# A change to a kernel

A Trainium2 kernel in raw Bass. Each change is traced through the code before it is run; then its result is given, and at the end why.

## The inputs

From the reference program:

~~~python
D_MODEL = 1024
BATCH = 1
SEQ = 256
DEPTH = 2
HEAD_DIM = 64
A_HEADS = 8
A_KV = 2
B_HEADS = 8
B_KV = 2
C_HEADS = 16
D_FF = 2816
GRID_W = 64
Q_BLOCK = 128
WINDOW = 128
NA_KH = 8
NA_KW = 16
ROPE_THETA = 10000.0
EPS = 1e-6
EVEN_IN = (A_HEADS + 2 * A_KV + B_HEADS + 2 * B_KV) * HEAD_DIM
EVEN_OUT = (A_HEADS + B_HEADS) * HEAD_DIM
ODD_IN = 3 * C_HEADS * HEAD_DIM
ODD_OUT = C_HEADS * HEAD_DIM
NEG_INF = -1e30
DEPTH_2 = 1
N_META = 16
BLK = 128
META_BLK = BLK
MLA_HEADS = 6
MLA_Q_RANK = 256
MLA_KV_RANK = 128
MLA_NOPE = 64
MLA_ROPE = 32
MLA_V = 64
DIFF_HEADS = 4
DIFF_QK = 32
DIFF_V = 2 * DIFF_QK
SWA_HEADS = 6
SWA_KV_HEADS = 2
SWA_HD = 64
REL_BUCKETS = 32
REL_MAX_DIST = 128
N_BIAS_HEADS = DIFF_HEADS + SWA_HEADS
D_FF_2 = -(-(8 * D_MODEL) // (3 * 256)) * 256
NEG_INF_2 = -1e30
D_IN = sum(IN_WIDTHS)
IN_OFFSETS = tuple(sum(IN_WIDTHS[:i + 1]) for i in range(len(IN_WIDTHS) - 1))
D_MIX = MLA_HEADS * MLA_V + DIFF_HEADS * DIFF_V + SWA_HEADS * SWA_HD
def setup_inputs(seed=0):
    out = dict(first_inputs(seed))
    for name, value in second_inputs(seed + 1).items():
        if name != "x":
            out[name + "_2"] = value
    return out
def setup_inputs(seed=0):
    import zlib
    import numpy as np
    out = dict(_drawn_inputs(seed))
    spreads = {}
    factors = {'a_q_norm': 5.744,
     'a_k_norm': 6.304,
     'b_sink': 8.0,
     'c_rel_bias': 2.761,
     'attn_norm_2': 3.943,
     'mla_q_norm_2': 8.0,
     'mla_kv_norm_2': 8.0,
     'diff_lambda_2': 64.0,
     'diff_subln_2': 39.177,
     'swa_sinks_2': 43.236,
     'ffn_norm_2': 4.041,
     'final_norm_2': 8.119}
    for name, (base, spread) in spreads.items():
        noise = np.random.default_rng([zlib.crc32(name.encode()), seed]).standard_normal(out[name].shape)
        drawn = base * np.exp(spread * noise) if base else spread * noise
        out[name] = __import__('jax').numpy.asarray(drawn.astype(out[name].dtype))
    for name, factor in factors.items():
        out[name] = (out[name] * factor).astype(out[name].dtype)
    return out
~~~

## The kernel

This version passes the check below. Parts that the changes do not touch are left out, as marked.

~~~python
import math
from contextlib import ExitStack
import numpy as np
import concourse.bass as bass
from concourse import mybir
F32 = mybir.dt.float32
F32R = mybir.dt.float32r
ACT = mybir.ActivationFunctionType
ALU = mybir.AluOpType
AX = mybir.AxisListType
P = 128
D = 1024
SEQ = 256
TT = SEQ // P
# ... lines 15 to 21 left out
HD = 64
GRID_W = 64
ROWS = SEQ // GRID_W
KH, KW = 8, 16
META = 16
KEYS2 = SEQ + META
KEY_AT = (0, P + META)
META_AT = P
SEEN = (P + META, KEYS2)
# ... lines 31 to 33 left out
N_BIAS = 10
REACH = KEYS2 - 1
NB_DIST = REACH + SEQ + 1
# ... lines 37 to 44 left out
SWA_ORDER = [0, 5, 4, 1, 2, 3]
# ... lines 46 to 51 left out
S_DK, S_DV, S_SK, S_SV, S_CQ, S_CKV, S_KR, S_KRR, S_TMP1, S_TMP2, S_V, S_DO = (
    0, 256, 512, 640, 768, 1024, 1152, 1184, 1312, 1344, 1376, 1760)
WORK = 3872
# ... lines 55 to 59 left out
DIFF_H, DQK = 4, 32
SWA_H = 6
LAM_INIT = 0.8 - 0.6 * math.exp(-0.3 * 0)
# ... lines 63 to 89 left out
        "ident": np.eye(P), "cos1": tiles(c1), "sin1": tiles(s1),
# ... lines 91 to 125 left out
    def __init__(self, u, q, k, base, rows, bias=None, mask=None, sink=None, t=None, v=None,
                 out=None, diff=None, rot=None):
        self.u, self.q, self.k, self.base, self.rows = u, q, k, base, rows
        self.bias, self.mask, self.sink, self.t, self.v, self.out, self.diff, self.rot = bias, mask, sink, t, v, out, diff, rot
def make_units():
    u = t = b = 0
    even, odd, second = [], [], []
# ... lines 133 to 149 left out
        at = [h in z for z in SWA_PAIRS].index(True)
# ... lines 151 to 157 left out
EVEN_U, ODD_U, SECOND_U = make_units()
LAST_OF_BIAS = {x.bias: x.u for x in ODD_U + SECOND_U if x.bias is not None}
N_BT = 4
N_PB = 4
ALL_UNITS = EVEN_U + ODD_U + SECOND_U
SECOND_PAIRS = [SECOND_U[i:i + 2] for i in range(0, len(SECOND_U), 2)]
# ... lines 164 to 178 left out
def out_bank(un):
    return BANK_NO[chunk_of(un)] % 2
# ... lines 181 to 186 left out
def diff_bank(pair):
    return 2 + BANK_NO["turned", pair] % 2
# ... lines 189 to 198 left out
def build(nc, a, out):
    ctx = ExitStack()
    with ctx:
        def sb(name, shape, dt=F32):
            return ctx.enter_context(nc.sbuf_tensor("sb_" + name, shape, dt))
        def sem(name):
            return ctx.enter_context(nc.semaphore(name))
# ... lines 206 to 213 left out
        work = sb("work", [P, TT, WORK])
# ... lines 215 to 221 left out
        small = sb("small", [P, 640])
        ones = sb("ones", [P, P])[:, :]
# ... lines 224 to 231 left out
        head_gain = sb("head_gain", [P, 2 * HD])
# ... lines 233 to 237 left out
        dist_dram = nc.dram_tensor("dist_dram", [N_BIAS, 2, NB_DIST], F32, kind="Internal").ap()
        near_dram = nc.dram_tensor("near_dram", [16, GRID_W, 2 * ROWS - 1, GRID_W], F32, kind="Internal").ap()
        far_dram = nc.dram_tensor("far_dram", [N_BIAS, SEQ, KEYS2], F32, kind="Internal").ap()
        gu = ctx.enter_context(nc.psum_tensor("gu", [P, 2, 2, 512], F32))
# ... lines 242 to 247 left out
        ident = const_of("ident")
# ... lines 249 to 267 left out
        gain_meta = kt[0:META, 6:10, :].rearrange("p a c -> p (a c)")[:, 0:D]
        def out_pair(kind, pair):
            at = OUT_ORDER[kind].index(pair)
            if at < 3:
                return hid_t[:, at, :, :].rearrange("p s c -> p (s c)")
            if at < 5:
                return out_t[:, at - 3, :]
# ... lines 275 to 280 stand in the diff
            c = 4 * un.out[0] + un.out[1]
            return hrstd[:, c:c + 4:2] if un.out[1] == 0 else hrstd[:, c:c + 3:2]
        def mixed(kind, b):
# ... lines 284 to 289 left out
        sq_sum, mean_sq, rstd = small[:, 0:24], small[:, 24:48], small[:, 48:72]
        hsum, hmean, hrstd = small[:, 72:104], small[:, 104:136], small[:, 136:168]
        neg_max, p_sum, e_sink, p_rcp = (
            small[:, c:c + TT * N_PB].rearrange("p (b t) -> p b t", b=N_PB) for c in range(460, 460 + 4 * TT * N_PB, TT * N_PB))
        sinks, neg_sinks = small[:, 184:198], small[:, 200:214]
        lam_e, lam = small[:, 216:218], small[:, 218:219]
        lam_s = small[:, 220:222]
        minus_half = small[:, 222:223]
        last_means = small[:, 214:216]
        meta_prob = small[:, 512:640].rearrange("p (b h t c) -> p b h t c", b=2, h=2, t=TT)
        lam_in = small[:, 224:352]
        lam_prod = small[:, 352:416]
# ... lines 302 to 308 stand in the diff
        bias_loaded = [sem(f"bias_loaded{i}") for i in range(N_BT)]
        x_loaded, consts_loaded, stored, dist_stored = sem("x_loaded"), sem("consts_loaded"), sem("stored"), sem("dist_stored")
        hi_done, lo_done, block_used = sem("hi_done"), sem("lo_done"), sem("block_used")
        squares, pool_step, rstd_ready, xn_ready = sem("squares"), sem("pool_step"), sem("rstd_ready"), sem("xn_ready")
        x_turned, h_hi, h_split, x_updated = sem("x_turned"), sem("h_hi"), sem("h_split"), sem("x_updated")
        inner_squares, inner_added = sem("inner_squares"), sem("inner_added")
        row_squares = sem("row_squares")
        sums_added, sums_made, mean_ready = sem("sums_added"), sem("sums_made"), sem("mean_ready")
        last_squares, last_gained, low_ready, high_ready, low_stored = (
# ... lines 318 to 324 stand in the diff
        half_copied, gu_summed, tanh_done, gated_ready = sem("half_copied"), sem("gu_summed"), sem("tanh_done"), sem("gated_ready")
        hidden_ready, hidden_hi, hidden_split = sem("hidden_ready"), sem("hidden_hi"), sem("hidden_split")
        y_first, dve_step, y_bank = sem("y_first"), sem("dve_step"), sem("y_bank")
        proj_ready, head_sums, head_rstd, prep_done = sem("proj_ready"), sem("head_sums"), sem("head_rstd"), sem("prep_done")
        meta_ready, job_done, job_copied = sem("meta_ready"), sem("job_done"), sem("job_copied")
        meta_exchanged = sem("meta_exchanged")
        scores_ready, max_ready, exp_ready = sem("scores_ready"), sem("max_ready"), sem("exp_ready")
        probs_ready, probs_turned, probs_t_ready = sem("probs_ready"), sem("probs_turned"), sem("probs_t_ready")
        pv_done, out_hi, out_split = sem("pv_done"), sem("out_hi"), sem("out_split")
        last_gain_loaded = sem("last_gain_loaded")
        q_table_loaded, even_row_made, even_row_copied = sem("q_table_loaded"), sem("even_row_made"), sem("even_row_copied")
        raw_copied, swapped, q_half, q_ready = sem("raw_copied"), sem("swapped"), sem("q_half"), sem("q_ready")
        keys_squared = sem("keys_squared")
# ... lines 338 to 344 stand in the diff
        latent_copied, latent_loaded = sem("latent_copied"), sem("latent_loaded")
        NORMS = [0, 1, 2, 3, 4, 5, 7, 8]
        INDEX = {j: i for i, j in enumerate(NORMS)}
# ... lines 348 to 372 left out
        NORM_OF = {"even": 1, "odd": 4, "second": 7}
        BLOCKS_BEFORE = {1: FIRST[1], 2: FIRST[3], 3: FIRST[4], 4: FIRST[5], 5: FIRST[7], 6: FIRST[8], 7: FIRST[10]}
        def wcol(t, c, w=P):
            return work[:, t, c:c + w]
        def latent_bank(step):
            return step % 2
# ... lines 379 to 385 stand in the diff
            def load(n, slot, src, width):
                if not isinstance(n, int) or n >= RING:
                    sp.wait_ge(lo_done, n - RING + 1)
                dst = w_raw[:, slot, 0:width[0] * width[1]].rearrange("p (k c) -> p k c", k=width[0])
                sp.dma_start(dst, src).then_inc(loaded[slot], 16)
            def ffn_loads(n0, gate, up, down):
# ... lines 392 to 397 left out
                def rows(n, slot, f):
                    src = down[bass.ds(f * P, P), :].rearrange("p (k c) -> p k c", k=1)
# ... lines 400 to 402 left out
                first = 0
                if n0 == 0:
# ... lines 405 to 408 left out
                    first = 1
# ... lines 410 to 477 left out
        def _(pool):
            steps = [0]
            def chain(ins):
                steps[0] += 1
                ins.then_inc(pool_step, 1)
                pool.wait_ge(pool_step, steps[0])
# ... lines 484 to 562 left out
            def axial_keys():
                pool.wait_ge(tables_ready, 1)
                pool.wait_ge(prep_done, 1)
                pool.wait_ge(proj_ready, 2)
                pool.wait_ge(head_rstd, 1)
                parts = lambda z: z.rearrange("p (h a c) -> p h a c", h=2, a=2)
                for t in range(TT):
# ... lines 570 to 577 left out
                    rs = hrstd[:, 16 + 2 * t:18 + 2 * t][:, :, None].broadcast_to([P, 2, HD])
# ... lines 579 to 582 left out
            def query_scales():
# ... lines 584 to 586 left out
                for pair in range(4):
                    pool.wait_ge(head_sums, 2 + pair)
# ... lines 589 to 594 left out
                    nc.gpsimd.tensor_tensor(per_token(hrstd), per_token(hmean), both(r_scale), ALU.mult).then_inc(head_rstd, 1)
            def expand_biases():
# ... lines 597 to 599 left out
                for at, key, n in ((KEY_AT[0], 0, P), (KEY_AT[1], P, P), (META_AT, -META, META)):
                    table_at = 0 if at == META_AT else NB_DIST
                    src = bass.AP(dist_dram.tensor, table_at + REACH + key, [[2 * NB_DIST, N_BIAS], [-1, SEQ], [1, n]])
                    pool.dma_start(far_dram[:, :, at:at + n], src).then_inc(expanded, 16)
            def near_table():
                pool.wait_ge(x_updated, 4 * INDEX[2] + 4)
                n_rows = 2 * ROWS - 1
                for r in range(n_rows):
                    src = bass.AP(a["c_rel_bias"].tensor, (KH - ROWS + r) * 31 + KW - 1, [[15 * 31, 16], [-1, GRID_W], [1, GRID_W]])
                    pool.dma_start(near_dram[:, :, r, :], src).then_inc(near_gathered, 16)
                pool.wait_ge(near_gathered, 16 * n_rows)
                halves_of = [near_rows[GRID_W * i:GRID_W * (i + 1)].rearrange("p h r c -> p h (r c)") for i in range(2)]
                for g in range(2):
# ... lines 613 to 620 left out
                    for r in range(0, 4 * n_rows, 2):
                        nc.gpsimd.tensor_tensor(rows[:, r:r + 2], rows[:, r:r + 2], mask, ALU.add).then_inc(near_masked, 1)
# ... lines 623 to 625 left out
            def query_tables():
                pool.wait_ge(x_turned, 4)
                pool.wait_ge(row_squares, TT)
# ... lines 629 to 635 stand in the diff
                for dst, src in [(meta_x[0:META, :], a["meta_tokens_2"]), (onehot[:, 0:NB_DIST], a["onehot"][:, 0:NB_DIST]),
                                 (far_mask, a["onehot"][0:N_BIAS, NB_DIST:]), (onehot[:, NB_DIST:], a["rel_bias_2"])]:
                    pool.dma_start(dst, src).then_inc(consts_loaded, 16)
                g = a["mla_q_norm_2"][0].rearrange("(k z c) -> k z c", c=1, z=P)
                for dst, src in [(cq_gain_col[:, 0:1], g[0]), (cq_gain_col[:, 1:2], g[1]),
                                 (ckv_gain_col, a["mla_kv_norm_2"][0].rearrange("(z c) -> z c", c=1))]:
                    pool.dma_start(dst, src).then_inc(consts_loaded, 16)
                g = a["a_q_norm"][0].rearrange("(z c) -> z c", c=1)
                for head in range(2):
                    pool.dma_start(q_gain_col[HD * head:HD * head + HD, :], g).then_inc(consts_loaded, 16)
# ... lines 646 to 651 stand in the diff
                sina = table("sina").rearrange("p t (a c) -> p t a c", a=2)
                for i, g in ((0, k_gain),):
                    nc.gpsimd.tensor_tensor(axial[:, 2 * i], table("cosa"), g[:, None, :].broadcast_to([P, TT, HD]), ALU.mult)
# ... lines 655 to 660 left out
                ins.then_inc(tables_ready, 1)
            def load_biases(b0, n):
                pool.wait_ge(expanded, 16 * 3)
                pool.wait_ge(near_stored, 64)
                for b in range(b0, b0 + n):
                    if b >= N_BT:
                        pool.wait_ge(max_ready, LAST_OF_BIAS[b - N_BT] + 1)
                    for i in range(2):
                        if b < 16:
                            dst = bias_t[GRID_W * i:GRID_W * (i + 1), b % N_BT, :, 0:SEQ]
                            src = bass.AP(near_dram.tensor, (b * GRID_W * (2 * ROWS - 1) + ROWS - 1 - i) * GRID_W,
                                          [[(2 * ROWS - 1) * GRID_W, GRID_W], [-2 * GRID_W, TT], [1, SEQ]])
                        else:
                            dst = bias_t[:, b % N_BT, i, 0:SEEN[i]]
                            head = b - 16 if b < 16 + DIFF_H else DIFF_H + SWA_ORDER[b - 16 - DIFF_H]
                            src = far_dram[head, i * P:(i + 1) * P, 0:SEEN[i]]
                        pool.dma_start(dst, src).then_inc(bias_loaded[b % N_BT], 16)
            nc.gpsimd.memset(minus_half, -0.5)
            nc.gpsimd.memset(ones, 1.0).then_inc(ones_set, 1)
# ... lines 680 to 715 left out
            pool.dma_start(gain_last, a["final_norm_2"][None, :].broadcast_to([P, D])).then_inc(last_gain_loaded, 16)
# ... lines 717 to 722 left out
        def _(act):
            def split_hi(n, slot, loads, w=BLK, first=False):
# ... lines 725 to 727 left out
                nc.scalar.activation(w_hi[:, slot, 0:w], w_raw[:, slot, 0:w], ACT.Copy).then_inc(hi_done, 1)
# ... lines 729 to 773 left out
            def meta_to_hi():
                act.wait_ge(meta_turned, 1)
                src = y[:, 2, 0:KT * META].rearrange("p (k c) -> p k c", k=KT)
# ... lines 777 to 799 left out
            def hidden_to_hi(tile, n_free, b, h=None):
# ... lines 801 to 803 left out
                nc.scalar.activation(hid_t[:, b if h is None else h, 0, :], hidden[:, b, :], ACT.Copy).then_inc(hidden_hi, 1)
            def ffn(n0, tile0):
# ... lines 806 to 809 left out
                nc.scalar.activation(rstd_row, y[:, 0, 0:SEQ], ACT.Copy).then_inc(row_copied, 1)
# ... lines 811 to 849 left out
            def exp(un):
# ... lines 851 to 853 left out
                if plain:
                    act.wait_ge(head_rstd, 2 + un.out[0])
# ... lines 856 to 868 left out
            def copy_probs(un):
                act.wait_ge(probs_turned, un.t + 1)
                if un.u >= SECOND_U[0].u:
                    first = un if un.diff or un.t % 2 == 0 else ALL_UNITS[un.u - 1]
                    act.wait_ge(pv_done, first.t)
                elif un.t >= 2:
                    act.wait_ge(pv_done, un.t - 1)
                w = SEQ + P if un.diff else 2 * SEQ
                ins = nc.scalar.activation(prob_t[:, un.t % 2, 0:w], y[:, turn_bank(un), 0:w], ACT.Copy)
                if un.diff:
                    ins = nc.scalar.activation(prob_t[0:META, un.t % 2, 2 * SEQ:], y[0:META, 1 - turn_bank(un), 0:SEQ], ACT.Copy)
                ins.then_inc(probs_t_ready, 1)
            def finish_unit(un):
# ... lines 882 to 889 stand in the diff
            def odd_attention(n):
                for j in range(-2, PAIRS):
                    if j >= 1:
# ... lines 893 to 909 left out
            def latent_copy(step):
                act.wait_ge(latent_made, step + 1)
                bank = gu[:, latent_bank(step), 1, :]
# ... lines 913 to 934 left out
            def second_mix(n0):
# ... lines 936 to 951 left out
                nc.scalar.activation(row6, y[:, 0, SEQ:2 * SEQ], ACT.Copy).then_inc(rows_copied, 1)
                split(5)
                for c in range(2):
                    act.wait_ge(k_turned, c + 1)
                    nc.scalar.activation(kt[:, c, :], y[:, 2 + c, 0:KEYS2], ACT.Copy).then_inc(k_copied, 1)
# ... lines 957 to 960 left out
                for j, pair in enumerate(SECOND_PAIRS):
# ... lines 962 to 979 left out
                    if j == 3:
                        act.wait_ge(k_turned, 3)
                        nc.scalar.activation(kt[:, 2, :], gu[:, 1, 1, 0:KEYS2], ACT.Copy).then_inc(k_copied, 1)
# ... lines 983 to 987 left out
                        split(15)
                    if pair[0].diff:
# ... lines 990 to 1002 stand in the diff
                            for t in range(TT):
                                ins = nc.scalar.activation(to[:, t * w:(t + 1) * w], wcol(t, c0, w), ACT.Square, accum_out=hsum[:, s0 + t:s0 + t + 1])
                            ins.then_inc(head_sums, 1)
                        act.wait_ge(meta_ready, 3)
                        nc.scalar.activation(mwork[0:MROWS, M_SQ:M_SQ + P], mwork[0:MROWS, M_CKV:M_CKV + P], ACT.Square,
                                             accum_out=hsum[0:MROWS, 4:5]).then_inc(head_sums, 1)
# ... lines 1009 to 1016 left out
            def even_mix(n0):
# ... lines 1018 to 1028 left out
                nc.scalar.activation(row6, y[:, 0, 0:SEQ], ACT.Copy).then_inc(even_row_copied, 1)
# ... lines 1030 to 1047 left out
                def keys(i):
# ... lines 1049 to 1051 left out
                    nc.scalar.activation(kt[:, at:at + 2, 0:SEQ], gu[:, 1, 1, :].rearrange("p (a c) -> p a c", a=2), ACT.Copy).then_inc(job_copied, 1)
# ... lines 1053 to 1131 left out
        def _(dve):
            steps = [0]
            def chain(ins):
                steps[0] += 1
                ins.then_inc(dve_step, 1)
                dve.wait_ge(dve_step, steps[0])
# ... lines 1138 to 1153 left out
            def to_x(version, b, scale):
# ... lines 1155 to 1157 left out
                else:
# ... lines 1159 to 1162 left out
                    src = mixed({2: "even", 5: "odd", 7: "second"}.get(version, "ffn"), b)
# ... lines 1164 to 1229 left out
            def meta_to_lo():
                dve.wait_ge(meta_hi, 1)
                src = y[:, 2, 0:KT * META].rearrange("p (k c) -> p k c", k=KT)
# ... lines 1233 to 1323 left out
            def heads_of(c0, n, w=HD):
                return work[:, :, c0:c0 + n * w].rearrange("p t (h c) -> p t h c", c=w)
# ... lines 1326 to 1403 left out
            def turn_rot(i):
# ... lines 1405 to 1407 left out
                tmp = mwork[0:rows, M_ROT:M_ROT + 2 * SEQ]
                chain(nc.vector.scalar_tensor_tensor(out=tmp, in0=gu[0:rows, latent_bank(step), 1, :], scalar=QK ** -0.5,
                                                     in1=rot_table[0:rows, :], op0=ALU.mult, op1=ALU.mult))
                nc.vector.tensor_tensor(qt[0:rows, 8 + i, :], tmp[:, 0:SEQ], tmp[:, SEQ:], ALU.add).then_inc(rot_copied, 1)
            def copy_second_probs(j):
                first, un = SECOND_PAIRS[j]
# ... lines 1414 to 1416 left out
                dve.wait_ge(pv_done, first.t)
                nc.vector.tensor_copy(prob_t[:, un.t % 2, 0:2 * SEQ], y[:, turn_bank(un), :]).then_inc(probs_t_ready, 1)
            def second_mix(n0):
                def split(m):
                    split_any(n0 + AHEAD + m)
                def add_metas(i):
                    parts = [[(1, M_DK, 512, y[:, 1, :])], [(2, M_CKV, 96, gu[:, 0, 1, 416:512]), (3, M_CKV + 96, 64, gu[:, 1, 1, 416:480])],
                             [(4, M_SK, 256, gu[:, 0, 1, 0:256])]][i]
                    for done, c0, w, src in parts:
                        dve.wait_ge(meta_exchanged, done)
                        z = mwork[0:MROWS, c0:c0 + w]
                        nc.vector.tensor_tensor(z, src[0:MROWS, :], z, ALU.add).then_inc(meta_ready, 1)
# ... lines 1429 to 1445 left out
                for j in range(len(SECOND_PAIRS)):
# ... lines 1447 to 1454 left out
                    if j == 3:
                        chunk_out(3, n0)
# ... lines 1457 to 1463 stand in the diff
                    if j not in COPY_BETWEEN:
                        copy_second_probs(j)
                    if j == 4:
# ... lines 1467 to 1473 stand in the diff
                        chunk_out(4, n0)
                    if j + 1 < len(SECOND_PAIRS):
                        for un in SECOND_PAIRS[j + 1]:
                            normalise(un)
                    if j < 3:
# ... lines 1479 to 1495 stand in the diff
                if un.u >= N_PB and ALL_UNITS[un.u - N_PB].diff and not ALL_UNITS[un.u - N_PB].diff[1]:
                    dve.wait_ge(probs_ready, ALL_UNITS[un.u - N_PB + 1].t + 1)
                src = gu[:, un.u % 2, 0, :]
                if un.bias is None and not un.mask:
                    chain(nc.vector.tensor_reduce(neg_max[:, b, :], src.rearrange("p (t c) -> p t c", t=TT), AX.X, ALU.max, negate=True))
                    dve.wait_ge(head_rstd, 2 + un.out[0])
                    nc.vector.tensor_tensor(neg_max[:, b, :], neg_max[:, b, :], query_scale(un), ALU.mult).then_inc(max_ready, 1)
                    return
                if un.bias is not None:
                    dve.wait_ge(bias_loaded[un.bias % N_BT], 32 * (un.bias // N_BT + 1))
                    added = bias_t[:, un.bias % N_BT, :, :]
                else:
                    added = table(un.mask)
                for t in range(TT):
                    w = width_of(un, t)
                    ins = nc.vector.tensor_tensor_reduce(out=prob[:, b, t, 0:w], in0=src[:, score_cols(un, t)], in1=added[:, t, 0:w], scale=1.0, scalar=-3e38,
                                                         op0=ALU.add, op1=ALU.max, accum_out=neg_max[:, b, t:t + 1])
                chain(ins)
                if un.sink is not None:
                    ins = nc.vector.tensor_scalar(neg_max[:, b, :], neg_max[:, b, :], -1.0, neg_sinks[:, un.sink:un.sink + 1], ALU.mult, ALU.min)
                else:
                    ins = nc.vector.tensor_scalar(neg_max[:, b, :], neg_max[:, b, :], -1.0, None, ALU.mult)
                ins.then_inc(max_ready, 1)
# ... lines 1519 to 1551 left out
            def odd_attention(n0, n):
                dve.wait_ge(odd_row_copied, 1)
                for j in range(-2, PAIRS):
# ... lines 1555 to 1567 left out
                    if j < PAIRS - 2:
                        to_heads(2 * j + 5, n0)
                        split_any(n + 1)
# ... lines 1571 to 1602 stand in the diff
                dve.wait_ge(dist_done, 1)
                for c0, c1, bank in ((0, 512, 3), (512, NB_DIST, 1)):
                    nc.vector.tensor_copy(dist_bias[:, 0, c0:c1], y[0:N_BIAS, bank, 0:c1 - c0])
                    ins = nc.vector.tensor_tensor(dist_bias[:, 1, c0:c1], y[0:N_BIAS, bank, 0:c1 - c0], far_mask[:, c0:c1], ALU.add)
# ... lines 1607 to 1662 left out
        def _(pe):
# ... lines 1664 to 1666 left out
            def first_transposes():
                pe.wait_ge(ident_loaded, 16)
                pe.wait_ge(gain_rows_loaded, 16)
                nc.tensor.transpose(gu[:, 1, 1, 0:2 * KT], gain_rows[0:2 * KT, :], ident[0:2 * KT, 0:2 * KT]).then_inc(gain_turned, 1)
# ... lines 1671 to 1941 left out
            def second_chunk(c, n0):
# ... lines 1943 to 1945 left out
                if c == 1:
                    pe.wait_ge(proj_ready, MIX["second"][4] + 1)
                if c == 2:
                    pe.wait_ge(proj_ready, MIX["second"][4] + 3)
# ... lines 1950 to 1953 left out
                for k in range(KT):
                    cols = slice(k * P, (k + 1) * P)
# ... lines 1956 to 1958 left out
                                               start=(k == 0 and i == 0), stop=(k == KT - 1 and i == 2))
                ins.then_inc(block_used, 1)
            def second_keys(dst, c0, m0):
# ... lines 1962 to 1967 stand in the diff
                    pe.wait_ge(k_copied, 2)
                    pe.wait_ge(chunk_ready, 1 + j // 2)
# ... lines 1970 to 1972 left out
                else:
                    pe.wait_ge(latent_copied, j - 1)
                    pe.wait_ge(rot_copied, 1 + (j == 9))
                for un in pair:
                    pe.wait_ge(max_ready, un.u - 1)
                for t in range(TT):
                    for un in pair:
                        rows = slice(un.base, un.base + un.rows)
                        ins = nc.tensor.matmul(gu[:, un.u % 2, 0, score_cols(un, t)], qt[rows, un.q, t * P:(t + 1) * P],
# ... lines 1982 to 1987 stand in the diff
                            rows = slice(un.rot[1], un.rot[1] + ROT)
                            ins = nc.tensor.matmul(gu[:, un.u % 2, 0, score_cols(un, t)], qt[rows, un.rot[0], t * P:(t + 1) * P],
                                                   kt[rows, 6, 0:SEEN[t]], start=False, stop=True, skip_group_check=True)
                            if t == TT - 1:
                                ins.then_inc(scores_ready, 1)
            def second_turn(j):
                units = [un for un in SECOND_PAIRS[j] if un.t is not None]
# ... lines 1995 to 1999 left out
                for t in range(TT):
                    if units[0].diff:
                        src = prob[:, units[0].u % N_PB, t, META_AT:META_AT + META]
                        dst = y[0:META, 1 - turn_bank(units[0]), t * P:(t + 1) * P]
                    else:
                        both = meta_prob[:, META_PROB[units[0].u], :, :, :].rearrange("p h t c -> p (h t c)")
                        src = both[:, t * META:(t + 3) * META]
# ... lines 2007 to 2009 left out
            def second_values(j):
                units = [un for un in SECOND_PAIRS[j] if un.t is not None]
                if j >= 7:
                    pe.wait_ge(latent_copied, len(LATENT_COPIES))
                for un in units:
                    for s_, v_ in bank_waits[un.t]:
                        pe.wait_ge(s_, v_)
# ... lines 2017 to 2027 stand in the diff
                    for un in units:
                        half = slice(HD * un.out[1], HD * un.out[1] + HD)
                        nc.tensor.matmul(y[half, 2 + out_bank(un), q0:SEQ], values_of(un, c), prob_t[:, un.t % 2, at:at + SEQ - q0],
                                         start=(c == 0), stop=False, skip_group_check=True)
                for un in units:
                    half = slice(HD * un.out[1], HD * un.out[1] + HD)
                    rows = slice(32 * un.out[1], 32 * un.out[1] + META)
                    nc.tensor.matmul(y[half, 2 + out_bank(un), 0:SEQ], values_of(un, 2, rows), prob_t[rows, :, 3 * P:4 * P],
                                     start=False, stop=True, skip_group_check=True).then_inc(pv_done, 1)
            def latent(step):
                bank = gu[:, latent_bank(step), 1, :]
# ... lines 2039 to 2042 left out
                else:
                    pe.wait_ge(rot_copied, LATENT_ROTS.index(step - 2) + 1)
                if step < 3:
                    pe.wait_ge(latent_scaled, step + 1)
# ... lines 2047 to 2115 left out
            def pair_values(units):
# ... lines 2117 to 2119 left out
                for c in range(2):
                    for un in units:
                        half = un.out[1]
# ... lines 2123 to 2126 left out
            def odd_attention(n0):
                pair = lambda j: ODD_U[2 * j:2 * j + 2]
# ... lines 2129 to 2219 left out
            def even_mix(n0):
                pair = lambda j: EVEN_U[2 * j:2 * j + 2]
# ... lines 2222 to 2261 left out
            def values_of(un, c, rows=slice(0, META)):
                kind, *z = un.v
                c0, m0 = {"e": (P + 256 * z[0], 0), "o": (0, 0), "d": (S_DV, M_DV), "s": (S_SV, M_SV),
                          "m": (S_V, M_V)}[kind]
                c0, m0 = c0 + HD * z[-1], m0 + HD * z[-1]
                return work[:, c, c0:c0 + HD] if c < 2 else mwork[rows, m0:m0 + HD]
            bank_waits, diff_bank_wait, last_user = {}, {}, {}
            for un in ALL_UNITS:
                if un.u == DIFF_BEFORE:
# ... lines 2271 to 2277 stand in the diff
                waits = []
                if un.u not in PAIR_NO and bank in last_user:
                    waits.append(last_user[bank])
                if un.diff:
                    last_user[bank] = (diff_copied, un.diff[0] + 1)
# ... lines 2283 to 2294 stand in the diff
                for q in second_rows(n0, 0, 4, 512, [(gu[:, 0, t, :], True) for t in range(TT)], [(y[0:MROWS, 1, :], True, 0)]):
                    pass
                second_chunk(0, n0)
# ... lines 2298 to 2306 left out
                for c in range(2):
                    second_keys(y[:, 2 + c, :], S_DK + P * c, M_DK + P * c).then_inc(k_turned, 1)
# ... lines 2309 to 2315 left out
                for j in range(len(SECOND_PAIRS)):
# ... lines 2317 to 2343 left out
                    if j == 3:
                        second_chunk(4, n0)
                    for step in {4: (3, 4, 5), 5: (9,)}.get(j, ()):
# ... lines 2347 to 2353 stand in the diff
                    if j >= 7:
                        half_block(n0 + IN2_BLOCKS, "second", j - 4, (0, 1))
                second_values(len(SECOND_PAIRS) - 1)
            def distance_biases():
                pe.wait_ge(consts_loaded, 16 * N_CONSTS)
# ... lines 2359 to 2412 left out
~~~

## The check

Each version is built for the chip and then run in the instruction-level simulator with its race detector on. The run must end, and the outputs must be finite and agree with the reference within bounds. A version can fail by a data race, a semaphore race, a deadlock, NaN or inf, wrong values, a read of memory that it has not written, or a refusal by the build. The simulator fills memory that was never written with NaN and refuses most reads of bytes that still belong to an earlier tile. The race detector takes semaphore waits and drains, with what follows from them, as order. Queue order serves between TensorE's matmuls and transposes, except in the row-tile case below; on another engine it does not order a compute instruction's write after an earlier compute instruction's read, whatever the distance. It also counts as data races, when nothing orders them, two engines on one PSUM bank and 32-partition quadrant, reads included; two matmuls from different row tiles of one tiling mode into one bank and quadrant; and two Pool instructions in which different Q7 cores both read or both write the same 16 partitions, the cores being counted from each operand's start partition. A wait on an engine's compute instruction covers its earlier compute instructions. Most reads of SBUF or PSUM bytes last written under another tensor's name are refused, padding included.

## Change 1, to the kernel above

~~~diff
--- before.py
+++ after.py
@@ -275,6 +275,9 @@
             return act_t[:, at, :]
         def out_of(un):
             return out_pair("odd" if is_odd(un) else "even" if in_pairs(un) else "second", un.out[0])
+        diff_out = work[:, :, S_DO:S_DO + SEQ]
+        diff_sq = work[:, :, S_DK:S_DK + SEQ]
+        diff_sums = gu[:, SECOND_PAIRS[6][0].u % 2, 0, SEEN[0] + SEEN[1]:SEEN[0] + SEEN[1] + TT * DIFF_H]
         def raw_q(c):
             return work[:, 0, E_RAW + SEQ * (c % 2):E_RAW + SEQ * (c % 2) + SEQ]
         def query_scale(un):
@@ -302,7 +305,7 @@
         q_gain_col, q_gain_swap = small[:, 448:449], small[:, 449:450]
         cq_gain_col, ckv_gain_col = small[:, 456:458], small[:, 458:459]
         r_square, r_scale = small[:, 452:454], small[:, 454:456]
-        k_gain, sub_gain = head_gain[:, 0:HD], head_gain[:, HD:2 * HD]
+        k_gain, sub_gain_col = head_gain[:, 0:HD], small[:, 450:451]
         loaded = [sem(f"loaded{i}") for i in range(RING)]
         gain_rows_loaded, gain_turned, gain_ready = sem("gain_rows_loaded"), sem("gain_turned"), sem("gain_ready")
         gains_loaded, ones_set = sem("gains_loaded"), sem("ones_set")
@@ -318,7 +321,7 @@
             sem("last_squares"), sem("last_gained"), sem("low_ready"), sem("high_ready"), sem("low_stored"))
         rows_made, rows_copied, x_scaled = sem("rows_made"), sem("rows_copied"), sem("x_scaled")
         k_turned, k_copied, chunk_ready = sem("k_turned"), sem("k_copied"), sem("chunk_ready")
-        latent_scaled, rot_copied, diff_scaled, diff_turned = sem("latent_scaled"), sem("rot_copied"), sem("diff_scaled"), sem("diff_turned")
+        latent_scaled, rot_copied, diff_scaled, diff_squared = sem("latent_scaled"), sem("rot_copied"), sem("diff_scaled"), sem("diff_squared")
         rot_half, w_qb_loaded = sem("rot_half"), sem("w_qb_loaded")
         meta_squares, meta_rstd, meta_xn_ready, meta_turned = sem("meta_squares"), sem("meta_rstd"), sem("meta_xn_ready"), sem("meta_turned")
         meta_hi, meta_split, out_squares, out_rstd = sem("meta_hi"), sem("meta_split"), sem("out_squares"), sem("out_rstd")
@@ -338,7 +341,7 @@
         qk_ready, odd_row_made, odd_row_copied = sem("qk_ready"), sem("odd_row_made"), sem("odd_row_copied")
         near_gathered, near_loaded, near_masked, near_stored = sem("near_gathered"), sem("near_loaded"), sem("near_masked"), sem("near_stored")
         lam_sums, lam_exp, dist_done, dist_ready = sem("lam_sums"), sem("lam_exp"), sem("dist_done"), sem("dist_ready")
-        tables_ready, diff_hi, diff_split = sem("tables_ready"), sem("diff_hi"), sem("diff_split")
+        tables_ready, diff_hi, diff_split, diff_rows = sem("tables_ready"), sem("diff_hi"), sem("diff_split"), sem("diff_rows")
         row_made, row_copied, scaled = sem("row_made"), sem("row_copied"), sem("scaled")
         expanded, ident_loaded = sem("expanded"), sem("ident_loaded")
         diff_copied, latent_made = sem("diff_copied"), sem("latent_made")
@@ -379,7 +382,7 @@
         def score_cols(un, t):
             at = t * SEQ if un.u < SECOND_U[0].u else t * SEEN[0]
             return slice(at, at + width_of(un, t))
-        N_CONSTS = 24
+        N_CONSTS = 25
         block = ctx.enter_context(nc.Block())
         @block.sync
         def _(sp):
@@ -629,7 +632,7 @@
                 pool.dma_start(q_turned, a["const"][:, N_CONST:N_CONST + N_TURNED]).then_inc(q_table_loaded, 16)
             def load_constants():
                 pool.dma_start(const[:, P:], a["const"][:, P:N_CONST]).then_inc(consts_loaded, 16)
-                for dst, src in [(k_gain, a["a_k_norm"][0]), (sub_gain, a["diff_subln_2"][0]),
+                for dst, src in [(k_gain, a["a_k_norm"][0]),
                                  (sinks[:, 0:8], a["b_sink"][0]), (sinks[:, 8:14], a["swa_sinks_2"][0]),
                                  (lam_in, a["diff_lambda_2"][0].rearrange("a b -> (a b)"))]:
                     pool.dma_start(dst, src[None, :].broadcast_to([P, src.shape[0]])).then_inc(consts_loaded, 16)
@@ -646,6 +649,9 @@
                     for c in range(0, HD, 16):
                         at = HD * head + c
                         pool.dma_start(q_gain_swap[at:at + 16, :], g[c ^ 16:(c ^ 16) + 16, :]).then_inc(consts_loaded, 16)
+                g = a["diff_subln_2"][0].rearrange("(z c) -> z c", c=1)
+                for head in range(2):
+                    pool.dma_start(sub_gain_col[HD * head:HD * head + HD, :], g).then_inc(consts_loaded, 16)
                 pool.dma_start(gain_meta, a["attn_norm_2"][0][None, :].broadcast_to([META, D])).then_inc(consts_loaded, 16)
             def axial_tables():
                 pool.wait_ge(consts_loaded, 16 * N_CONSTS)
@@ -882,8 +888,8 @@
                 if un.diff:
                     act.wait_ge(pv_done, un.t + 1)
                     h = un.diff[0]
-                    dst = work[:, :, S_DO + HD * h:S_DO + HD * h + HD]
-                    nc.scalar.activation(dst, y[:, 2 + out_bank(un), 0:P].rearrange("p (t c) -> p t c", t=TT), ACT.Copy).then_inc(diff_copied, 1)
+                    half = slice(HD * (h % 2), HD * (h % 2) + HD)
+                    nc.scalar.activation(diff_out[half, h // 2, :], y[half, 2 + out_bank(un), 0:SEQ], ACT.Copy).then_inc(diff_copied, 1)
                 elif un.u in PAIR_NO:
                     act.wait_ge(pv_done, un.t + 1)
                     nc.scalar.activation(out_of(un)[:, 0:SEQ], y[:, 2 + out_bank(un), 0:SEQ], ACT.Copy).then_inc(out_hi, 1)
@@ -990,13 +996,13 @@
                         copy_probs(pair[1])
                     else:
                         copy_probs(pair[0])
-                    if j == 6:
-                        for i in range(2):
-                            act.wait_ge(diff_turned, i + 1)
-                            nc.scalar.activation(out_pair("second", 3 + i)[:, 0:SEQ], y[:, diff_bank(i), 0:SEQ], ACT.Copy).then_inc(diff_hi, 1)
                     if j + 1 < len(SECOND_PAIRS):
                         for un in SECOND_PAIRS[j + 1]:
                             exp(un)
+                    if j == 6:
+                        for i in range(2):
+                            act.wait_ge(diff_scaled, i + 1)
+                            nc.scalar.activation(out_pair("second", 3 + i)[:, 0:SEQ], diff_out[:, i, :], ACT.Copy).then_inc(diff_hi, 1)
                     if j == 1:
                         act.wait_ge(proj_ready, used + 2)
                         for c0, w, s0, to in ((S_CQ, 256, 0, q_latent), (S_CKV, P, 2, kv_latent)):
@@ -1457,7 +1463,7 @@
                     if j == 5:
                         turn_rot(1)
                     if j + 1 < len(SECOND_PAIRS):
-                        scores(SECOND_PAIRS[j + 1][0])
+                        scores(SECOND_PAIRS[j + 1][0], diff_sums_out if j == 5 else None)
                         if j in COPY_BETWEEN:
                             copy_second_probs(j)
                         scores(SECOND_PAIRS[j + 1][1])
@@ -1467,7 +1473,7 @@
                         split(15)
                     if j == 6:
                         for i in range(2):
-                            diff_lo(i)
+                            diff_scale(i)
                     if j == 2:
                         chunk_out(2, n0)
                     if j == 3:
@@ -1479,17 +1485,20 @@
                         split(9 + 2 * j)
                     if j == 4:
                         turn_rot(0)
-                        diff_sums()
-                    if j == 5:
-                        diff_scale()
+                        diff_squares()
+                    if j == 6:
+                        for i in range(2):
+                            diff_lo(i)
                     if j in (6, 7):
                         inner_scale(range(4 * (j - 6), 4 * (j - 5)))
                 for un in SECOND_PAIRS[-1]:
                     if un.u in PAIR_NO:
                         pair_lo(un)
-            def scores(un):
+            def scores(un, first=None):
                 b = un.u % N_PB
                 dve.wait_ge(scores_ready, un.u + 1)
+                if first:
+                    first()
                 before = [z.t for z in ALL_UNITS if z.u <= un.u - N_PB and z.t is not None]
                 if before:
                     dve.wait_ge(probs_turned, before[-1] + 1)
@@ -1571,32 +1580,24 @@
                         n += 2
                 pair_lo(ODD_U[-1])
                 return n
-            diff_out = work[:, :, S_DO:S_DO + DIFF_H * HD].rearrange("p t (h c) -> p t h c", c=HD)
-            def diff_sums():
+            def diff_squares():
                 dve.wait_ge(diff_copied, DIFF_H)
-                tmp = heads_of(S_DK, DIFF_H)
-                for i in range(TT):
-                    ins = nc.vector.tensor_tensor(tmp[:, i], diff_out[:, i], diff_out[:, i], ALU.mult)
-                chain(ins)
-                nc.vector.tensor_reduce(hsum[:, 8:16].rearrange("p (t h) -> p t h", t=TT), tmp, AX.X, ALU.add).then_inc(head_sums, 1)
-            def diff_scale():
-                dve.wait_ge(head_rstd, 9)
-                rs = hrstd[:, 8:16].rearrange("p (t h) -> p t h", t=TT)
-                for i in range(TT):
-                    ins = nc.vector.tensor_tensor(diff_out[:, i], diff_out[:, i], rs[:, i, :, None].broadcast_to([P, DIFF_H, HD]), ALU.mult)
-                chain(ins)
-                for i in range(TT):
-                    ins = nc.vector.scalar_tensor_tensor(out=diff_out[:, i], in0=diff_out[:, i], scalar=1.0 - LAM_INIT,
-                                                         in1=sub_gain[:, None, :].broadcast_to([P, DIFF_H, HD]), op0=ALU.mult, op1=ALU.mult)
-                ins.then_inc(diff_scaled, 1)
+                nc.vector.tensor_tensor(diff_sq, diff_out, diff_out, ALU.mult).then_inc(diff_squared, 1)
+            def diff_sums_out():
+                nc.vector.tensor_copy(hsum[:, 8:16], diff_sums).then_inc(head_sums, 1)
+            def diff_scale(i):
+                dve.wait_ge(diff_rows, i + 1)
+                nc.vector.scalar_tensor_tensor(out=diff_out[:, i, :], in0=diff_out[:, i, :], scalar=sub_gain_col,
+                                               in1=y[:, diff_bank(i), 0:SEQ], op0=ALU.mult, op1=ALU.mult).then_inc(diff_scaled, 1)
             def diff_lo(i):
                 dve.wait_ge(diff_hi, i + 1)
                 dst = out_pair("second", 3 + i)
-                nc.vector.tensor_tensor(dst[:, SEQ:], y[:, diff_bank(i), 0:SEQ], dst[:, 0:SEQ].bitcast(F32),
+                nc.vector.tensor_tensor(dst[:, SEQ:], diff_out[:, i, :], dst[:, 0:SEQ].bitcast(F32),
                                         ALU.subtract).then_inc(diff_split, 1)
             def sinks_lambda_distances():
                 dve.wait_ge(consts_loaded, 16 * N_CONSTS)
                 nc.vector.tensor_scalar(neg_sinks, sinks, -1.0, None, ALU.mult)
+                chain(nc.vector.tensor_scalar(sub_gain_col, sub_gain_col, 1.0 - LAM_INIT, None, ALU.mult))
                 lp = lam_in.rearrange("p (a s c) -> p a s c", a=2, s=2)
                 chain(nc.vector.tensor_tensor(lam_prod.rearrange("p (a c) -> p a c", a=2), lp[:, :, 0, :], lp[:, :, 1, :], ALU.mult))
                 nc.vector.tensor_reduce(lam_s, lam_prod.rearrange("p (a c) -> p a c", a=2), AX.X, ALU.add).then_inc(lam_sums, 1)
@@ -1962,6 +1963,15 @@
                 for t in range(TT):
                     nc.tensor.transpose(dst[:, KEY_AT[t]:KEY_AT[t] + P], wcol(t, c0), ident)
                 return nc.tensor.transpose(dst[:, META_AT:META_AT + META], mwork[0:META, m0:m0 + P], ident[0:META, 0:META])
+            def sum_squares():
+                pe.wait_ge(diff_squared, 1)
+                for i in range(2):
+                    for t in range(TT):
+                        for e in range(2):
+                            rows = slice(HD * e, HD * e + HD)
+                            c = DIFF_H * t + 2 * i + e
+                            nc.tensor.matmul(diff_sums[:, c:c + 1], diff_sq[rows, i, t * P:(t + 1) * P], ones[rows, 0:1],
+                                             start=False, stop=True, skip_group_check=True)
             def second_scores(j):
                 pair = SECOND_PAIRS[j]
                 if j < 4:
@@ -1982,6 +1992,8 @@
                                                kt[rows, un.k, 0:SEEN[t]], start=(t == 0), stop=(un.rot is None), skip_group_check=True)
                         if un.rot is None and t == TT - 1:
                             ins.then_inc(scores_ready, 1)
+                    if j == 6 and t == 0:
+                        sum_squares()
                 if pair[0].rot is not None:
                     for t in range(TT):
                         for un in pair:
@@ -2017,11 +2029,11 @@
                 pe.wait_ge(probs_t_ready, units[-1].t + 1)
                 if units[0].diff:
                     un = units[0]
+                    half = slice(HD * (un.diff[0] % 2), HD * (un.diff[0] % 2) + HD)
                     turned = prob_t[:, un.t % 2, :]
-                    for t, c, at in ((0, 0, 0), (0, 2, 2 * SEQ), (1, 0, P), (1, 1, SEQ), (1, 2, 2 * SEQ + P)):
-                        n = P if c < 2 else META
-                        ins = nc.tensor.matmul(y[:, 2 + out_bank(un), t * HD:(t + 1) * HD], turned[0:n, at:at + P],
-                                               values_of(un, c), start=(c == 0), stop=(c == 2))
+                    for c, n, q0, at in ((0, P, 0, 0), (1, P, P, SEQ), (2, META, 0, 2 * SEQ)):
+                        ins = nc.tensor.matmul(y[half, 2 + out_bank(un), q0:SEQ], values_of(un, c), turned[0:n, at:at + SEQ - q0],
+                                               start=(c == 0), stop=(c == 2), skip_group_check=True)
                     ins.then_inc(pv_done, 1)
                     return
                 for c, q0, at in ((0, 0, 0), (1, P, SEQ)):
@@ -2271,7 +2283,7 @@
                     for pair in range(2):
                         bank = BANK_NO["turned", pair] % 2
                         diff_bank_wait[pair] = last_user[bank]
-                        last_user[bank] = (diff_split, pair + 1)
+                        last_user[bank] = (diff_scaled, pair + 1)
                 if un.t is None:
                     continue
                 bank = out_bank(un)
@@ -2283,12 +2295,14 @@
                 elif un.u in PAIR_NO:
                     last_user[bank] = (out_split, PAIR_NO[un.u] + 1)
                 bank_waits[un.t] = waits
-            def turn_diff(pair):
-                pe.wait_ge(diff_scaled, 1)
+            def diff_rstd_rows(pair):
+                pe.wait_ge(head_rstd, 9)
                 pe.wait_ge(*diff_bank_wait[pair])
                 for t in range(TT):
-                    ins = nc.tensor.transpose(y[:, diff_bank(pair), t * P:(t + 1) * P], wcol(t, S_DO + pair * P), ident)
-                ins.then_inc(diff_turned, 1)
+                    c = 8 + DIFF_H * t + 2 * pair
+                    ins = nc.tensor.matmul(y[:, diff_bank(pair), t * P:(t + 1) * P],
+                                           hrstd[:, c:c + 2, None].broadcast_to([P, 2, HD]), ident, start=True, stop=True)
+                ins.then_inc(diff_rows, 1)
             def second_mix(n0):
                 used = MIX["second"][4]
                 pe.wait_ge(meta_split, 1)
@@ -2347,7 +2361,7 @@
                         latent(step)
                     if j == 6:
                         for pair in range(2):
-                            turn_diff(pair)
+                            diff_rstd_rows(pair)
                         pe.wait_ge(latent_copied, len(LATENT_COPIES))
                         half_block(n0 + IN2_BLOCKS, "second", 0, (0, 1))
                         half_block(n0 + IN2_BLOCKS, "second", 1, (0, 1))
~~~

### Trace

1. The hunks in order.
- New names: `diff_out` (work columns 1760:2016, both t), `diff_sq` (work columns 0:256, both t), `diff_sums` (gu, bank of `SECOND_PAIRS[6][0].u % 2`, 8 columns from 416, since SEEN = (144, 272)).
- `sub_gain` becomes `sub_gain_col` = small[:, 450:451]. Semaphores: `diff_turned` goes, `diff_squared` and `diff_rows` come. N_CONSTS goes 24 to 25.
- `load_constants`: one row load is dropped, two column loads are added.
- ACT `finish_unit` copies a diff head to a partition half. The `diff_hi` copies move after exp and read `diff_out`.
- DVE: `diff_sums_out` runs inside `scores` at j == 5. `diff_squares` is at j == 4, `diff_scale(i)` and `diff_lo(i)` at j == 6.
- PE: `sum_squares` goes in `second_scores(6)`. Diff values are produced already turned. `diff_rstd_rows` replaces `turn_diff`. The `last_user` entry becomes `diff_scaled`.

2. Constants count. The removed load is 1 and the `for head in range(2)` loads are 2, so 24 - 1 + 2 = 25. Every load increments `consts_loaded` by 16 and waiters use `16 * N_CONSTS`. Partitions 0:64 and 64:128 of column 450 are both written. Printed neighbours are 448:449, 449:450 and 452:454, so there is no overlap among printed slices.

3. Gain scaling. `chain(nc.vector.tensor_scalar(sub_gain_col, sub_gain_col, 1.0 - LAM_INIT, ...))` follows `dve.wait_ge(consts_loaded, 16 * N_CONSTS)`, and the chain waits for completion. The later pointer-scalar read is ordered. The factor 1 - LAM_INIT is applied once here and gone from `diff_scale`, so the values stay equal.

4. Diff values. Old pieces for t=1 were prob_t columns 128:256 (c=0), 256:384 (c=1) and 640:768 (meta); for t=0, 0:128 and 512:640. New: c=0 reads 0:256 into output 0:256; c=1 reads 256:384 into 128:256; c=2 reads 512:768 into 0:256. Same products, with the operands swapped, so the output is [64, 256] on half h % 2. Start on c=0 clears that half's quadrants, and the c=0 output covers all 256 columns, so the rest accumulates. Row spans are 128, 128 and then 16, which are different tiling modes and not two row tiles of one mode. That is sound.

5. The ACT copy. `diff_out[half, h // 2, :]` reads `y[half, 2 + out_bank(un), 0:SEQ]`, both at the same partition half. For h = 0..3 it fills (0:64, 0), (64:128, 0), (0:64, 1), (64:128, 1). `diff_squares` waits `diff_copied` 4, so all four are written before the square.

6. `diff_sq` occupies S_DK columns 0:256, where the old tmp for DIFF_H * 64 = 256 columns also lay. The PE reads of those key columns precede `k_turned`, which ACT awaits for `k_copied`. PE needs that before diff scores, hence before `diff_copied`, on which DVE waits. Ordered.

7. Which units make up pair 6? There are 8 diff units in pairs 0-3, then 6 SWA units in pairs 4-6, then MLA. Score matmuls at t=0 cover columns 0:144 and at t=1 144:416, so columns 416:424 are free. `sum_squares` is called after t=0 for both units. The t=0 start has cleared the whole bank's bits, so `start=False` on fresh columns overwrites. The columns c = 4t + 2i + e take 0..7 once each. Nothing is accumulated across calls, and the numbers would be right.

8. Do the `sum_squares` matmuls respect row tiles? Running the loop:
- i=0, t=0, e=0: rows 0:64, stationary `diff_sq[0:64, 0, 0:128]`, output `diff_sums[:, 0:1]`, 128 partitions.
- i=0, t=0, e=1: rows 64:128, output `diff_sums[:, 1:2]`, 128 partitions.
- i=0, t=1: the same with columns 4 and 5.
- i=1, t=1, e=1: rows 64:128, column 7.
All have K=64 and M=128, so one tiling mode of 64-row tiles, alternating between row tiles 0 and 64. All write the same gu bank and all four quadrants.

The only wait is `pe.wait_ge(diff_squared, 1)` before the first; nothing separates e=0 from e=1. The Trainium skill's PSUM page states that different row tiles must not access one bank at the same time and that software must synchronize them. It measured error 1004 at 4 or more columns and silently wrong sums at 1-2. Disjoint columns do not help, since the conflict is by bank and quadrant. Queue order does not serve across row tiles in the check. This is a race on every schedule.

9. Comparison with the surrounding code. Score matmuls of a pair go to `gu[:, un.u % 2, 0, ...]`, so the two units use different banks. The final meta matmuls in `second_values` use rows 0:16 and 32:48, but outputs on different halves, hence different quadrants. The rot matmuls have 32 rows against the scores' row spans. The new loop is the one printed place where two equal-sized row tiles reach one bank and quadrant with no wait between them. In addition, whichever 64-row tile the unit in that bank uses for its score at t=0 or t=1, it neighbours a `sum_squares` matmul from the opposite tile in the same bank.

10. `diff_sums_out`: DVE waits `scores_ready` for pair 6's first unit, which sits on its t=1 matmul, later in the queue than `sum_squares`. A wait on an engine's compute instruction covers its earlier compute instructions. The copy then precedes this unit's `max_ready`, and PE waits on that before reusing the bank for pair 7. This part is ordered.

11. `diff_rstd_rows`: out[m, n] = sum over p of hrstd[p, c + m // 64] * ident[p, n] = hrstd[n, c + m // 64]. Column 8 + 4t + 2*pair matches hsum 8:16 in t, head order. K=128, fp32 operands in SBUF, output 128 columns per t: legal. A step-0 stationary pattern is only a later-dim step.

12. `diff_scale(i)`: in0 in SBUF, in1 in PSUM, pointer scalar in SBUF, so only one tensor is in PSUM. ACT waits `diff_scaled` i+1, DVE `diff_lo` waits `diff_hi` i+1. Both diff_scale calls precede both diff_lo calls, so no cycle appears. ACT runs exp of pair 7 before the wait, and DVE has run the scores of pair 7 before `diff_scale`, so that order agrees. The rest of PE's j == 6 order is left out.

13. Weighing. The count, layout, algebra, operand legality and semaphore thresholds hold. The remaining fault is certain: eight back-to-back matmuls alternating between row tiles 0 and 64 into one bank and all quadrants, with no wait between them. No build rule seen refuses them, since each is legal alone. The forecast is a data race reported at `sum_squares`.

Verdict before the run: it fails with a data race (chance of passing: 7 in 100).

### Result

The version was refused by the build.

~~~text
AssertionError: matmul: the stationary operand (lhsT) lowers to [[640, 128], [1, 2], [0, 64]], which must be a [K, M] pattern with exactly one free dimension (got 3 dims including the partition dim); slice or rearrange lhsT so its free dims merge (the compiler back end: "RHS AP can only have one free dimension")
  line 2407, in _: mix(step[2], FIRST[step[1]], j)
  line 2389, in mix: second_mix(n0)
  line 2364, in second_mix: diff_rstd_rows(pair)
  line 2303, in diff_rstd_rows: ins = nc.tensor.matmul(y[:, diff_bank(pair), t * P:(t + 1) * P],
~~~

## Trying a fix

The build refuses the stationary operand in `diff_rstd_rows`: `[[640, 128], [1, 2], [0, 64]]` is 128 partitions of `small`, two `hrstd` columns one element apart, and each repeated 64 times. Steps 1 and 0 cannot merge, so two free dimensions remain where one is allowed. Change 1's `hrstd[:, c:c + 2, None].broadcast_to([P, 2, HD])` made it. The repair can give each head its own stationary operand, one column repeated 64 times, written to that head's 64 output partitions. No other printed stationary operand has this shape. The refusal hid the row-tile race of step 8, which is mended too: one K=128 matmul per `i`, `t` against two half-indicator columns. They fit in `head_gain[:, HD:HD + 2]`, which `sub_gain` vacated; DVE writes them, because Pool memsets starting at partition 64 would cross Q7 cores.

~~~diff
--- before.py
+++ after.py
@@ -307,4 +307,5 @@
         r_square, r_scale = small[:, 452:454], small[:, 454:456]
         k_gain, sub_gain_col = head_gain[:, 0:HD], small[:, 450:451]
+        half_ones = head_gain[:, HD:HD + 2]
         loaded = [sem(f"loaded{i}") for i in range(RING)]
         gain_rows_loaded, gain_turned, gain_ready = sem("gain_rows_loaded"), sem("gain_turned"), sem("gain_ready")
@@ -1597,4 +1598,7 @@
             def sinks_lambda_distances():
                 dve.wait_ge(consts_loaded, 16 * N_CONSTS)
+                for head in range(2):
+                    for e in range(2):
+                        nc.vector.memset(half_ones[HD * head:HD * head + HD, e:e + 1], 1.0 if e == head else 0.0)
                 nc.vector.tensor_scalar(neg_sinks, sinks, -1.0, None, ALU.mult)
                 chain(nc.vector.tensor_scalar(sub_gain_col, sub_gain_col, 1.0 - LAM_INIT, None, ALU.mult))
@@ -1968,9 +1972,7 @@
                 for i in range(2):
                     for t in range(TT):
-                        for e in range(2):
-                            rows = slice(HD * e, HD * e + HD)
-                            c = DIFF_H * t + 2 * i + e
-                            nc.tensor.matmul(diff_sums[:, c:c + 1], diff_sq[rows, i, t * P:(t + 1) * P], ones[rows, 0:1],
-                                             start=False, stop=True, skip_group_check=True)
+                        c = DIFF_H * t + 2 * i
+                        nc.tensor.matmul(diff_sums[:, c:c + 2], diff_sq[:, i, t * P:(t + 1) * P], half_ones,
+                                         start=False, stop=True, skip_group_check=True)
             def second_scores(j):
                 pair = SECOND_PAIRS[j]
@@ -2301,6 +2303,7 @@
                 for t in range(TT):
                     c = 8 + DIFF_H * t + 2 * pair
-                    ins = nc.tensor.matmul(y[:, diff_bank(pair), t * P:(t + 1) * P],
-                                           hrstd[:, c:c + 2, None].broadcast_to([P, 2, HD]), ident, start=True, stop=True)
+                    for e in range(2):
+                        ins = nc.tensor.matmul(y[HD * e:HD * e + HD, diff_bank(pair), t * P:(t + 1) * P],
+                                               hrstd[:, c + e:c + e + 1].broadcast_to([P, HD]), ident, start=True, stop=True)
                 ins.then_inc(diff_rows, 1)
             def second_mix(n0):
~~~

Each `hrstd` operand now has one free dimension of step 0 and count 64, and its outputs cover both halves. The four sums use full rows, so no two 64-row tiles meet among them; `diff_squared` also covers the earlier DVE memsets. New risks are a left-out user of the second half of `head_gain`, a refusal of step 0, and a race in left-out order around the moved copies. These leave passing likelier than not. Chance of passing: 74 in 100.

The patched version passed the check.

The run confirms that the refusal is gone and that the patched version passes in the simulator; it was not run on a chip. The patch cures the fault and keeps the change, at the price of two 64-column matmuls where one of 128 was meant. Copying the repeated columns into one contiguous 128-column operand on DVE would keep a single matmul. No run tested the `sum_squares` hunk alone, so its need is not proven by a run. The four matmuls there make eight sums, two each, not four. The line that calls `sinks_lambda_distances` is left out, so that the memsets come earlier on DVE cannot be read from the printed code.

## Why change 1 failed

The two free dimensions here merge only if the outer step equals the inner step times the inner count; that product is 0 and the outer step is 1. The rule of one free dimension comes from the build's message, which quotes the compiler back end. Before the change, `turn_diff` transposed `wcol(t, S_DO + pair * P)`, a contiguous slice of 128 columns with a single free dimension, which the rule allows.

On a chip. The build refuses this version, so no program exists and nothing reaches a chip.

The trace in hindsight. Step 11 went wrong. It had the right lines and the right algebra, then closed on "A step-0 stationary pattern is only a later-dim step". The step of 0 was indeed harmless, as the patched version shows; the number of free dimensions was not counted.

Step 13 then repeated "operand legality" among the things that hold.

The fault of step 8 has grounds in the printed code and in the stated check, but no run shows it: the build stopped first, and the patched version no longer has those matmuls. Ranking it first was wrong even if it is real.

To carry over. When a change feeds a matmul's stationary operand from a broadcast or multi-dimensional view, write out its [step, count] pairs and check that the free dimensions merge into one. Do this before ranking faults that need a built program.
